# A change to a kernel

A Trainium2 kernel in Tile. Each change is traced through the code before it is run; then its result is given, and at the end why.

## The inputs

From the reference program:

~~~python
D_MODEL = 1024
BATCH = 1
SEQ = 256
DEPTH = 2
N_BRANCHES = 4
BRANCH_WIDTH = D_MODEL // N_BRANCHES
MOBA_HEADS = 4
MOBA_HEAD_DIM = BRANCH_WIDTH // MOBA_HEADS
MOBA_BLOCK = 256
MOBA_TOPK = 3
Q_BLOCK = 128
CONV_WIDTH = 3
POOL_WINDOWS = (2, 4, 8, 16)
POOL_GROUP = BRANCH_WIDTH // len(POOL_WINDOWS)
DIFF_HEADS = 4
DIFF_V_DIM = BRANCH_WIDTH // DIFF_HEADS
DIFF_QK_DIM = DIFF_V_DIM // 2
REL_BUCKETS = 32
REL_MAX_DIST = 128
N_ATTN_HEADS = MOBA_HEADS + DIFF_HEADS
N_MIX_SLICES = 10
W_IN_WIDTH = N_MIX_SLICES * BRANCH_WIDTH + N_BRANCHES * D_MODEL
D_FF_DENSE = 2816
N_EXPERTS = 8
TOP_K_EXPERTS = 2
D_FF_EXPERT = 3584
N_DENSE = (DEPTH + 1) // 2
N_MOE = DEPTH // 2
RMS_EPS = 1e-6
SUBLN_EPS = 1e-5
NEG_INF = -1e30
kernel_name = "hybrid_moba_conv_pool_diffattn_moe"
_drawn_inputs = setup_inputs
def setup_inputs(seed: int = 0) -> dict:
    key = jax.random.key(seed)
    ks = jax.random.split(key, 20)
    def nrm(k, shape, scale):
        return jax.random.normal(k, shape, jnp.float32) * scale
    return {
        "x": nrm(ks[0], (BATCH, SEQ, D_MODEL), 1.0),
        "bias_table": nrm(ks[1], (REL_BUCKETS, N_ATTN_HEADS), 0.5),
        "mix_norm_g": 1.0 + nrm(ks[2], (DEPTH, D_MODEL), 0.05),
        "w_in": nrm(ks[3], (DEPTH, D_MODEL, W_IN_WIDTH), D_MODEL ** -0.5),
        "conv_w": nrm(ks[4], (DEPTH, CONV_WIDTH, BRANCH_WIDTH), CONV_WIDTH ** -0.5),
        "pool_w": nrm(ks[5], (DEPTH, len(POOL_WINDOWS), POOL_GROUP, POOL_GROUP), POOL_GROUP ** -0.5),
        "pool_scale": 1.0 + nrm(ks[6], (DEPTH, BRANCH_WIDTH), 0.1),
        "diff_lambda": nrm(ks[7], (DEPTH, 4, DIFF_QK_DIM), 0.1),
        "diff_subln_g": 1.0 + nrm(ks[8], (DEPTH, DIFF_V_DIM), 0.05),
        "branch_proj": nrm(ks[9], (DEPTH, N_BRANCHES, BRANCH_WIDTH, D_MODEL), BRANCH_WIDTH ** -0.5),
        "w_out": nrm(ks[10], (DEPTH, D_MODEL, D_MODEL), D_MODEL ** -0.5),
        "ffn_norm_g": 1.0 + nrm(ks[11], (DEPTH, D_MODEL), 0.05),
        "dense_w1": nrm(ks[12], (N_DENSE, D_MODEL, D_FF_DENSE), D_MODEL ** -0.5),
        "dense_w3": nrm(ks[13], (N_DENSE, D_MODEL, D_FF_DENSE), D_MODEL ** -0.5),
        "dense_w2": nrm(ks[14], (N_DENSE, D_FF_DENSE, D_MODEL), D_FF_DENSE ** -0.5),
        "moe_router": nrm(ks[15], (N_MOE, D_MODEL, N_EXPERTS), D_MODEL ** -0.5),
        "moe_w1": nrm(ks[16], (N_MOE, N_EXPERTS, D_MODEL, D_FF_EXPERT), D_MODEL ** -0.5),
        "moe_w3": nrm(ks[17], (N_MOE, N_EXPERTS, D_MODEL, D_FF_EXPERT), D_MODEL ** -0.5),
        "moe_w2": nrm(ks[18], (N_MOE, N_EXPERTS, D_FF_EXPERT, D_MODEL), D_FF_EXPERT ** -0.5),
        "final_norm_g": 1.0 + nrm(ks[19], (D_MODEL,), 0.05),
    }
def setup_inputs(seed=0):
    import zlib
    import numpy as np
    out = dict(_drawn_inputs(seed))
    spreads = {}
    factors = {}
    for name, (base, spread) in spreads.items():
        noise = np.random.default_rng([zlib.crc32(name.encode()), seed]).standard_normal(out[name].shape)
        drawn = base * np.exp(spread * noise) if base else spread * noise
        out[name] = __import__('jax').numpy.asarray(drawn.astype(out[name].dtype))
    for name, factor in factors.items():
        out[name] = (out[name] * factor).astype(out[name].dtype)
    return out
~~~

## The kernel

This version passes the check below. Parts that the changes do not touch are left out, as marked.

~~~python
import math
from contextlib import ExitStack
import numpy as np
import concourse.bass as bass
import concourse.tile as tile
from concourse import mybir
F32 = mybir.dt.float32
F32R = mybir.dt.float32r
BF16 = mybir.dt.bfloat16
I32 = mybir.dt.int32
U32 = mybir.dt.uint32
AF = mybir.ActivationFunctionType
ALU = mybir.AluOpType
AX = mybir.AxisListType
PSUM = bass.MemoryType.PSUM
DRAM = bass.MemoryType.DRAM
P = 128
D = 1024
S = 256
KC = D // P
NT = S // P
DEPTH = 2
BW = 256
FF = 2816
NE = 8
FE = 3584
CHUNKS = ((0, 1024), (1024, 1024), (2048, 1024), (3072, 512))
# ... lines 28 to 34 left out
RMS_EPS = 1e-6
ROOT_D = 32.0
SUBLN_EPS = 1e-5
LAM_INIT = [0.8 - 0.6 * math.exp(-0.3 * i) for i in range(DEPTH)]
EXT = 384
RAW_BUFS = 3
SPLIT_BUFS = 3
# ... lines 42 to 48 stand in the diff
NMIX = M_CNT + 2 * S
def cap(slot):
    return SLIM if slot >= NE - NSLIM else P
def _consts():
    c = np.zeros((P, NCONST), np.float32)
    c[:, C_U:C_U + P] = np.triu(np.ones((P, P)), 1)
    c[:, C_IOTA:C_IOTA + P] = np.arange(1, P + 1)
# ... lines 56 to 58 left out
    c[:, C_CAP:C_CAP + 8] = [cap(at + 1) for at in range(NE - 1)] + [cap(0)]
    return c
def _mixer_consts():
    c = np.zeros((P, NMIX), np.float32)
    c[:, M_J:M_J + P] = np.eye(P)[::-1]
    for g, w in enumerate(POOL_WINDOWS):
# ... lines 65 to 79 left out
class Stream:
    def __init__(self, nc, split_pool, specs, raws, fine=(), whole=()):
        self.nc, self.sp, self.specs, self.raws, self.fine, self.whole = nc, split_pool, specs, raws, fine, whole
        self.freed = set()
# ... lines 84 to 86 left out
        self.nraw = 0
        self.nsplit = 0
        self.ntake = 0
    def load(self, n=1):
        for _ in range(n):
            if self.nraw == len(self.specs):
                return
# ... lines 94 to 105 stand in the diff
        t, a = self.made[self.nsplit]
        hi = self.sp.tile([P, 2048], F32R, name="whi", tag="whi")
        lo = self.sp.tile([P, 2048], F32R, name="wlo", tag="wlo")
        n = 2048 // parts
        self.open = t, a, hi, lo, [slice(q * n, (q + 1) * n) for q in range(parts)]
    def high(self, q):
        t, a, hi, lo, cols = self.open
        self.nc.scalar.copy(out=hi[:, cols[q]], in_=t[:, cols[q]])
    def low(self, q, eng=None):
        t, a, hi, lo, cols = self.open
        (eng or self.nc.vector).tensor_sub(lo[:, cols[q]], t[:, cols[q]], hi[:, cols[q]])
    def done(self):
        t, a, hi, lo, cols = self.open
        self.open = None
        self.made[self.nsplit] = (hi.rearrange("p (a b) -> p a b", a=a), lo.rearrange("p (a b) -> p a b", a=a))
        self.free(self.nsplit)
        self.nsplit += 1
        while self.nsplit in self.whole:
            self.nsplit += 1
    def free(self, i=None):
        self.freed.add(self.ntake - 1 if i is None else i)
        while self.nfree in self.freed:
            self.nfree += 1
        self.load(self.nfree + len(self.raws) - self.nraw)
    def begin(self):
        if self.open is not None or self.nsplit == len(self.specs):
            return
        self.start(4 if self.nsplit in self.fine else 1)
        for q in range(len(self.open[4])):
            self.high(q)
    def finish(self, eng=None):
        if self.open is None:
            return
        for q in range(len(self.open[4])):
            self.low(q, eng)
        self.done()
    def split(self):
        self.begin()
        self.finish()
    def ahead(self, n):
        while self.nsplit < min(self.ntake + n, len(self.specs)):
            self.split()
    def take(self, look=2):
# ... lines 149 to 152 left out
        if self.ntake - 1 in self.whole:
# ... lines 154 to 156 left out
def trunk(tc, x, bias_table, mix_norm_g, w_in, conv_w, pool_w, pool_scale, diff_lambda, diff_subln_g,
          branch_proj, w_out, ffn_norm_g, dense_w1, dense_w3, dense_w2, moe_router, moe_w1, moe_w3,
          moe_w2, final_norm_g, identity, consts, mconsts, onehot, out):
    nc = tc.nc
    ctx = ExitStack()
    with ctx:
        ctx.enter_context(tc.manual_schedule())
        cp = ctx.enter_context(tc.tile_pool(name="cp", bufs=1))
# ... lines 165 to 171 left out
        spl = ctx.enter_context(tc.tile_pool(name="spl", bufs=SPLIT_BUFS))
        np_ = ctx.enter_context(tc.tile_pool(name="np", bufs=1))
        hp = ctx.enter_context(tc.tile_pool(name="hp", bufs=1))
        sm = ctx.enter_context(tc.tile_pool(name="sm", bufs=4))
# ... lines 176 to 179 left out
        mm = nc.tensor.matmul
        def mm3(o, lhs, rhs, first, last):
            mm(o, lhsT=lhs[0], rhs=rhs[0], start=first, stop=False)
            mm(o, lhsT=lhs[0], rhs=rhs[1], start=False, stop=False)
            mm(o, lhsT=lhs[1], rhs=rhs[0], start=False, stop=last)
        def copy_act(o, i):
            nc.scalar.copy(out=o, in_=i)
        xs = cp.tile([P, NT, D], F32, name="xs")
        ident = cp.tile([P, P], F32, name="ident")
        for t in range(NT):
            for n in range(2):
                f = slice(n * 512, (n + 1) * 512)
                nc.sync.dma_start(out=xs[:, t, f], in_=x[0, t * P:(t + 1) * P, f])
# ... lines 193 to 197 left out
        mix_cols = {n: i * BW for i, n in enumerate(["qa", "ka", "va", "xb", "bb", "cb", "pc", "qd", "kd", "vd"])}
        branch_order = (2, 1, 0, 3)
        specs = []
        for l in range(DEPTH):
            specs += [win_spec(l, mix_cols[n]) for n in mix_names]
            for b in branch_order:
                gates = [win_spec(l, 10 * BW + b * D + j * 256) for j in range(4)]
                proj = [branch_proj[l, b].rearrange("(k p) n -> p k n", p=P)]
                specs += proj + gates if b == branch_order[-1] else gates + proj
            wo = w_out[l].rearrange("(k p) n -> p k n", p=P)
            specs += [wo[:, 4 * k:4 * k + 4, n * 512:(n + 1) * 512] for n in range(2) for k in range(2)]
            if l % 2 == 0:
# ... lines 210 to 213 left out
                for u in range(FF // 256 + 1):
                    if u < FF // 256:
                        specs += [up[0][u], up[1][u]]
                    if u > 0:
                        specs.append(dn[u - 1])
        st = Stream(nc, spl, specs, [(rawp, "raw")] * RAW_BUFS, range(2))
        cst = cp.tile([P, NCONST], F32, name="cst")
# ... lines 221 to 236 left out
        def small_loads(oh):
# ... lines 238 to 245 left out
            nc.gpsimd.dma_start(out=dl.rearrange("p l m d -> p (l m d)"),
                                in_=diff_lambda.rearrange("l m d -> (l m d)").partition_broadcast(P))
# ... lines 248 to 262 left out
        def new_ss():
            return sm.tile([P, 2], F32, name="ss", tag="ss")
        def split_pair(pool, shape, tag, bufs=None):
# ... lines 266 to 298 left out
        class Norm:
# ... lines 300 to 322 left out
            def low(self, t, b):
                o = self.part_of(t, b)
                nc.vector.tensor_sub(self.hT[1][o], self.h.pop((t, b)), self.hT[0][o])
# ... lines 326 to 374 left out
        def setup_bias(mx, oh):
# ... lines 376 to 382 left out
            src = bass.AP(tensor=scr.tensor, offset=scr.offset, ap=[[1, P], [EXT, 8], [1, S]])
# ... lines 384 to 419 left out
        def mixer(l, mx, nxt, mtag, spare, idle):
# ... lines 421 to 522 left out
                    on = mx.tile([P, 512], F32, name="on", tag="s2")
# ... lines 524 to 540 left out
            def pool_sums():
# ... lines 542 to 547 left out
                cn = cmx[:, M_CNT:M_CNT + 2 * S].rearrange("p (c s) -> p c s", c=2)
# ... lines 549 to 558 left out
            def pool_mm():
# ... lines 560 to 567 left out
                for c in range(2):
                    sc = vecs[:, 44 + 2 * l + c:45 + 2 * l + c]
# ... lines 570 to 582 left out
            def step():
# ... lines 584 to 602 left out
            for i in range(6):
                s = []
                s.append((lambda h=i: d_S(h)) if i < 4 else None)
                if 0 <= i - 1 < 4:
                    s.append(lambda h=i - 1: d_T(h))
                if 0 <= i - 2 < 4:
                    s.append(lambda h=i - 2: d_V(h))
                d_steps.append(s)
            d_steps.append([d_N])
            d_steps.append([None, d_NT])
            begun = nxt.first(st)
            for name in mix_names:
                w = None if begun else st.take(0)
                after = []
                if name in ("va", "vd"):
                    pt = begun.pop(0)
                    u[name] = mx.tile([P, NT, BW], F32, name=name, tag=name)
                    copy_act(u[name].rearrange("p t c -> p (t c)"), pt)
                else:
                    pt = proj_T(w)
                    p3 = pt.rearrange("p (c s) -> p c s", c=2)
                    if name == "pc":
                        copy_act(ppad[:, :, 16:], p3)
                        after.append(pool_sums)
                    elif name == "cb":
                        nc.vector.tensor_mul(upad[:, :, 2:], p3, u["xb"])
                        after.append(conv)
                    elif name == "bb":
# ... lines 631 to 633 left out
                        copy_act(y[1][0], cv)
                        nc.vector.tensor_sub(y[1][1], cv, y[1][0])
                        after.append(pool_mm)
                    else:
                        u[name] = mx.tile([P, 2, S], F32, name=name, tag=name)
                        sc = {"qa": 64 ** -0.5, "qd": 32 ** -0.5}.get(name, 1.0)
                        nc.scalar.activation(out=u[name], in_=p3, func=AF.Copy, scale=sc)
                if l == 0 and name == "vd":
                    hk[0] = setup_bias(mx, oh)
                    after.append(lambda: setup_lam(mx))
                if l == 0 and name == "kd":
                    setup_bias2(hk[0])
                step()
                for f in after:
# ... lines 648 to 653 left out
            def branch(b, w, j):
                pt = wk("bp")
                for g in range(2):
                    c = slice((2 * j + g) * P, (2 * j + g + 1) * P)
# ... lines 658 to 669 left out
            for bi, b in enumerate(branch_order[:-1]):
                tg = []
                for j in range(4):
                    tg.append(gate())
                    step()
                w = st.take(0)
                for j in range(4):
                    pt = branch(b, w, j)
                    dst = mg_at(mg, j)
                    o = dst if bi == 0 else tg[j]
                    nc.vector.scalar_tensor_tensor(out=o, in0=tg[j], scalar=1.0, in1=pt, op0=ALU.add, op1=ALU.mult)
                    if bi > 0:
                        nc.vector.tensor_add(dst, dst, tg[j])
                step()
# ... lines 684 to 688 left out
            for j in range(4):
                pt = branch(b, w, j)
                o = mx.tile([P, 512], F32, name="pj", tag="t2", bufs=5)
                copy_act(o, pt)
                pj.append(o)
            step()
            mT = split_pair(hp, [P, KC, S], mtag)
            def merged(j):
                dst, hi, lo = mg_at(mg, j), mg_at(mT[0], j), mg_at(mT[1], j)
                nc.scalar.mul(out=hi, in_=dst, mul=0.5)
                nc.vector.scalar_tensor_tensor(out=lo, in0=dst, scalar=0.5, in1=hi.bitcast(F32),
                                               op0=ALU.mult, op1=ALU.subtract)
            for j in range(4):
                g = gate()
                dst = mg_at(mg, j)
                nc.vector.scalar_tensor_tensor(out=pj[j], in0=g, scalar=1.0, in1=pj[j], op0=ALU.add, op1=ALU.mult)
                nc.vector.tensor_add(dst, dst, pj[j])
                if j < 3:
                    step()
                    idle()
                merged(j)
            step()
            return mT
        def out_proj(mT, nxt, early):
            def block(pt, w2, t, ks):
                c = slice(t * P, (t + 1) * P)
# ... lines 715 to 718 left out
            hooks = []
            for n in range(2):
                w2 = [st.take(0), st.take(0)]
                for t in range(NT):
                    pt = acc("wo")
                    for k in range(KC):
                        if n == 1 and t == 0 and k == 1:
                            nxt.scale()
                        if n == 1 and t == 0 and k == 5:
                            early.begin()
                        if n == 1 and t == 1 and k == 4:
                            early.start(4)
                            early.high(0)
                        for kk, f in hooks:
# ... lines 733 to 736 left out
                        st.ahead(2)
                    if n == 1 and t == 1:
                        nxt.close(t, n, pt, early)
                        return
                    residual(t, n, pt)
                    hooks = nxt.part(t, n)
# ... lines 743 to 749 stand in the diff
            ya = [[acc("ya") for n in range(2)] for t in range(NT)]
            gT = [None] * NU
            def up(w):
                pt = wk("ab")
                rows_T(pt, w, hT)
                return pt
            def down(i, w, t, n):
                c = slice(t * P, (t + 1) * P)
                f = slice(n * 512, (n + 1) * 512)
# ... lines 759 to 762 left out
            def g_split(g):
                gp = split_pair(fp, [P, 2, S], "g", bufs=2)
                gf = [z.rearrange("p c s -> p (c s)") for z in gp]
                copy_act(gf[0], g)
                nc.vector.tensor_sub(gf[1], g, gf[0])
                return gp
            def g_turn(g):
                pt = wk("gt")
# ... lines 771 to 800 left out
            for n in range(2):
# ... lines 802 to 805 left out
                for q in range(2):
                    st.low(2 * n + q)
            st.done()
# ... lines 809 to 817 left out
            nxt.low(0, 0)
            down(NU - 1, wl[1], 1, 1)
            nxt.close(1, 1, ya[1][1], st)
        class Route:
            def __init__(self, l, mp, gb, tag):
                self.mp, self.gb = mp, gb
# ... lines 824 to 826 left out
                self.r = sm.tile([P, NT], F32, name="rr", tag="rr", **one)
                self.lp = sm.tile([P, NT, NE], F32, name="lp", tag="lp", **one)
                self.lg = sm.tile([P, NT, NE], F32, name="lgr", tag="lgr", **one)
                self.m8 = sm.tile([P, NT, 8], F32, name="m8", tag="m8", **one)
                self.i8 = sm.tile([P, NT, 8], U32, name="i8", tag="i8", **one)
                self.fi = sm.tile([P, NT, 2], F32, name="fi", tag="fi", **one)
                self.oh = [sm.tile([P, NT, NE], F32, name=f"oh{q}", tag=f"oh{q}", **one) for q in range(2)]
                self.mkb = sm.tile([P, NT, NE], BF16, name="mkb", tag="mkb", **one)
                self.po = sm.tile([P, NT, NE], F32, name="po", tag="po", **one)
                self.sel = None
            def scale(self):
                for n in range(2):
                    nc.scalar.mul(out=self.gb[n], in_=self.gb[n], mul=ROOT_D)
            def rows(self, t, ns=range(2)):
                for n in ns:
                    f = slice(n * 512, (n + 1) * 512)
                    nc.vector.scalar_tensor_tensor(out=self.hn[:, t, f], in0=xs[:, t, f], scalar=self.r[:, t:t + 1],
                                                   in1=self.gb[n], op0=ALU.mult, op1=ALU.mult)
            def turn(self, t, n):
                pt = wk("xt")
                for k in range(4):
                    c = slice((4 * n + k) * P, (4 * n + k + 1) * P)
                    nc.tensor.transpose(pt[:, k * P:(k + 1) * P], xs[:, t, c], ident)
                xT = self.mp.tile([P, 4, P], F32, name="xT", tag="g", bufs=2)
                for q in range(2):
                    copy_act(xT[:, 2 * q:2 * q + 2, :], pt[:, q * S:(q + 1) * S].rearrange("p (k t) -> p k t", k=2))
                self.xT = xT
            def logits(self, t, n, row=None):
                pl = wk("pl")
                for k in range(4):
                    mm(pl[:, 0:NE], lhsT=self.xT[:, k, :], rhs=rt[:, 4 * n + k, :], start=k == 0, stop=k == 3)
                if row is not None:
                    self.rows(t, (n,))
                if n == 0:
                    nc.vector.tensor_copy(out=self.lp[:, t, :], in_=pl[:, 0:NE])
                else:
                    nc.vector.tensor_add(self.lg[:, t, :], pl[:, 0:NE], self.lp[:, t, :])
            def choose(self, t):
# ... lines 865 to 867 left out
                for q in range(2):
                    nc.vector.tensor_scalar(out=self.oh[q][:, t, :], in0=cst[:, C_I8:C_I8 + 8],
                                            scalar1=self.fi[:, t, q:q + 1], scalar2=None, op0=ALU.is_equal)
                nc.vector.tensor_add(self.mkb[:, t, :], self.oh[0][:, t, :], self.oh[1][:, t, :])
            def place(self, t, qs):
                if qs[0] == 0:
                    self.pp = wk("pp")
                for q in qs:
                    mm(self.pp[:, 0:NE], lhsT=upperb if q == t else onesb, rhs=self.mkb[:, q, :], start=q == 0,
                       stop=q == t)
            def placed(self, t):
                nc.vector.scalar_tensor_tensor(out=self.po[:, t, :], in0=self.pp[:, 0:NE], scalar=1.0,
                                               in1=self.mkb[:, t, :], op0=ALU.add, op1=ALU.mult)
            def select(self, place, c, base=0, ts=range(NT)):
                if ts[0] == 0:
                    self.sel = self.mp.tile([P, NT, P], F32, name="sel", tag="sel", bufs=1)
                for t in ts:
                    nc.vector.tensor_scalar(out=self.sel[:, t, :], in0=cst[:, c:c + P], scalar1=float(base),
                                            scalar2=place(t), op0=ALU.add, op1=ALU.is_equal)
                return self.sel
            def first(self, ts):
                return self.select(lambda t: self.po[:, t, 0:1], C_IOTA, 0, ts)
            def part(self, t, n):
                sumsq(t, n, self.ss[t])
                if n == 0:
                    hooks = [(3, lambda: self.turn(t, 0)), (6, lambda: self.logits(t, 0))]
                    if t == NT - 1:
                        hooks.append((6, lambda: nc.vector.tensor_mul(self.hn[:, t, 0:512], xs[:, t, 0:512], self.gb[0])))
                    return hooks
                rstd(self.ss[t], self.r[:, t:t + 1])
                def settle():
                    self.choose(t)
                    self.rows(t)
                def position():
# ... lines 902 to 908 stand in the diff
                       rhs=self.sel[:, t, :], start=t == 0 and k % 4 == 0, stop=t == NT - 1 and k % 4 == 3)
            def close(self, t, n, pt, mst):
                f = slice(0, 512)
                self.ga = ga = [acc("ga") for _ in range(2)]
                residual(t, 1, pt)
                mst.low(0)
                mst.high(1)
                mst.low(1)
                self.gather(ga, (0, 1), 0)
                sumsq(t, 1, self.ss[t])
                self.turn(t, 1)
                rstd(self.ss[t], self.r[:, t:t + 1])
                self.gather(ga, (2, 3), 0)
                self.logits(t, 1, True)
                nc.scalar.activation(out=self.hn[:, t, f], in_=self.hn[:, t, f], func=AF.Copy, scale=self.r[:, t:t + 1])
                for q in range(2, 4):
                    mst.high(q)
# ... lines 926 to 930 left out
                self.gather(ga, (7,), 0)
                self.placed(t)
                self.first(range(t, t + 1))
                for q in range(2, 4):
                    mst.low(q)
                mst.done()
# ... lines 937 to 944 stand in the diff
            def s_(name, shape, dt=F32):
                return sm.tile(shape, dt, name=name, tag=name, bufs=1)
            gt = s_("gt", [P, NT, NE])
            ci = s_("ci", [P, 1], I32)
            pos = s_("pos", [P, NE, NT])
            gts = s_("gts", [P, NE, NT])
            def gates():
                de = s_("de", [P, NT, 1])
                nc.vector.tensor_sub(de, m8[:, :, 1:2], m8[:, :, 0:1])
                nc.vector.tensor_mul(de, de, route.r.unsqueeze(2))
                ee = s_("ee", [P, NT, 1])
                nc.scalar.activation(out=ee, in_=de, func=AF.Exp, scale=ROOT_D)
                w0 = s_("w0", [P, NT, 1])
                nc.vector.tensor_scalar_add(w0, ee, 1.0)
                nc.vector.reciprocal(w0, w0)
                w1 = s_("w1", [P, NT, 1])
                nc.vector.tensor_mul(w1, ee, w0)
                for t in range(NT):
                    nc.vector.tensor_scalar_mul(gt[:, t, :], oh[0][:, t, :], w0[:, t, :])
                    nc.vector.scalar_tensor_tensor(out=gt[:, t, :], in0=oh[1][:, t, :], scalar=w1[:, t, :],
                                                   in1=gt[:, t, :], op0=ALU.mult, op1=ALU.add)
                nc.scalar.activation(out=warm, in_=mhalf, func=AF.Silu)
            def rank():
                pp = misc("pc")
                for t in range(NT):
                    mm(pp[:, 0:NE], lhsT=onesb, rhs=route.mkb[:, t, :], start=t == 0, stop=t == NT - 1)
                cn = s_("cn", [P, NE])
                nc.vector.tensor_copy(out=cn, in_=pp[:, 0:NE])
                key = s_("key", [P, NE])
                nc.vector.scalar_tensor_tensor(out=key, in0=cn, scalar=8.0, in1=cst[:, C_KEY:C_KEY + NE],
                                               op0=ALU.mult, op1=ALU.add)
                km = s_("km", [P, 8])
                ki = s_("ki", [P, 8], U32)
                nc.vector.max(out=km, in_=key)
                nc.vector.max_index(out=ki, in_max=km, in_values=key)
                kf = s_("kf", [P, 8])
                nc.vector.tensor_copy(out=kf, in_=ki)
                ei = s_("ei", [P, 8], I32)
                nc.vector.tensor_copy(out=ei, in_=kf)
# ... lines 984 to 1004 stand in the diff
                                              skip_runtime_bounds_check_because="an index among the eight counts")
            def place(s):
                return lambda t: pos[:, (s - 1) % NE, t:t + 1]
            def share(s, t):
                return gts[:, (s - 1) % NE, t:t + 1]
            def slim(s):
                return s >= NE - NSLIM
            def select(s):
                return route.select(place(s), C_IOTA2 if slim(s) else C_IOTA)
            def sel_T(sel):
                pt = misc("st")
                for t in range(NT):
                    nc.tensor.transpose(pt[:, t * P:(t + 1) * P], sel[:, t, :], ident)
                sT = mp.tile([P, NT, P], F32R, name="sT", tag="sT", bufs=4)
                copy_act(sT, pt[:, 0:S].rearrange("p (t s) -> p t s", t=2))
                return sT
            class Tokens:
# ... lines 1022 to 1027 left out
                def part(self, b, pt=None):
                    ks = slice(4 * b, 4 * b + 4)
                    if pt is None:
                        pt = misc("ga")
                        for t in range(NT):
                            route.gather({b: pt}, range(4 * b, 4 * b + 4), t)
                    i = pt.rearrange("p (k s) -> p k s", k=4)
                    if self.slim:
                        copy_act(self.x[:, ks, :], i)
                    else:
                        copy_act(self.x[:, 0, ks, :], i)
                        nc.vector.tensor_sub(self.x[:, 1, ks, :], i, self.x[:, 0, ks, :])
                def at(self, kk):
# ... lines 1041 to 1043 left out
            def up(xg, s, i, look, hooks={}):
# ... lines 1045 to 1049 left out
                for z in range(nt):
                    w = mst.take(look)
                    for k in range(ks):
                        kk = ks * z + k
                        x = xg.at(kk)
                        if slim(s):
                            for h in range(2):
                                mm(pts[0][h * SLIM:(h + 1) * SLIM, 0:hw], lhsT=x[h], rhs=w[:, k, h * hw:(h + 1) * hw],
                                   start=kk == 0, stop=kk == KC - 1)
                        else:
                            for n, pt in enumerate(pts):
                                f = slice(n * 512, (n + 1) * 512)
                                mm3(pt, x, (w[0][:, k, f], w[1][:, k, f]), kk == 0, kk == KC - 1)
                    if slim(s):
                        mst.free()
                    for f in hooks.get(z * 4 // nt, ()):
                        f()
                return [pt[:, 0:hw] for pt in pts] if slim(s) else pts
            def silu(pa):
                g = mp.tile([P, 512], F32, name="g", tag="g", bufs=2)
                nc.scalar.activation(out=g[:, 0:pa.shape[1]], in_=pa, func=AF.Silu)
                return g[:, 0:pa.shape[1]]
            def g_T(s, gs):
                if slim(s):
                    g = gs[0]
                    n = g.shape[1]
                    pt = misc("gt")
                    for q in range(n // P):
                        nc.tensor.transpose(pt[:, q * P:(q + 1) * P], g[:, q * P:(q + 1) * P], ident)
                    gp = mp.tile([P, 1024], F32, name="gf", tag="gTh")
                    copy_act(gp[:, 0:n], pt[:, 0:n])
                    return gp
                gp = split_pair(mp, [P, 1024], "gT")
                for n, g in enumerate(gs):
                    pt = misc("gt")
                    f = slice(n * 512, (n + 1) * 512)
                    for q in range(4):
                        nc.tensor.transpose(pt[:, q * P:(q + 1) * P], g[:, q * P:(q + 1) * P], ident)
                    copy_act(gp[0][:, f], pt)
                    nc.vector.tensor_sub(gp[1][:, f], pt, gp[0][:, f])
                return gp
            def down(yp, gp, s, i, look, hooks={}):
                half = CHUNKS[i][1] // 2 // P
                for z in range(half):
                    w = mst.take(look)
                    first, last = i == 0 and z == 0, i == len(CHUNKS) - 1 and z == half - 1
                    if slim(s):
                        for n in range(2):
                            f = slice(n * 512, (n + 1) * 512)
                            for h in range(2):
                                mm(yp[n][h * SLIM:(h + 1) * SLIM, :], lhsT=gp[:, z * P + h * SLIM:z * P + (h + 1) * SLIM],
                                   rhs=w[:, h, f], start=first, stop=last)
                        mst.free()
                    else:
                        for k in range(2):
                            c = slice((z + k * half) * P, (z + k * half + 1) * P)
                            for n in range(2):
                                f = slice(n * 512, (n + 1) * 512)
                                mm3(yp[n], (gp[0][:, c], gp[1][:, c]), (w[0][:, k, f], w[1][:, k, f]),
                                    first and k == 0, last and k == 1)
                    for f in hooks.get(z * 4 // half, ()):
                        f()
            def y_split(yp, n):
                ys = split_pair(mp, [P, 512], "ys")
                copy_act(ys[0], yp[n])
                nc.vector.tensor_sub(ys[1], yp[n], ys[0])
                return ys
            def scatter(s, ys, sT, n):
                f = slice(n * 512, (n + 1) * 512)
                for t in range(NT):
                    pt = misc("sc")
                    mm(pt, lhsT=sT[:, t, :], rhs=ys[0], start=True, stop=False)
                    mm(pt, lhsT=sT[:, t, :], rhs=ys[1], start=False, stop=True)
                    o = xs[:, t, f]
                    nc.vector.scalar_tensor_tensor(out=o, in0=pt, scalar=share(s, t), in1=o, op0=ALU.mult, op1=ALU.add)
            def overflow(s):
                base = cap(s)
                sel = route.select(place(s), C_IOTA, base)
# ... lines 1128 to 1132 left out
                over = spl.tile([P, 2, D], F32, name="over", tag="wlo")
                two = spl.tile([P, 4, 512], F32, name="two", tag="wlo")
                yo = over[:, 0, :]
                xo = over[:, 1, :].rearrange("p (k s) -> p k s", k=KC)
                for b in range(2):
                    pt = wk("go")
                    for t in range(NT):
                        route.gather({b: pt}, range(4 * b, 4 * b + 4), t)
                    nc.vector.tensor_copy(out=xo[:, 4 * b:4 * b + 4, :], in_=pt.rearrange("p (c s) -> p c s", c=4))
                for i in range(FE // 512):
                    ab = []
                    for w_ in (moe_w1, moe_w3):
                        pt = wk("uo")
                        for z in range(2):
                            t_ = spl.tile([P, 2048], F32, name="wo_", tag="whi")
# ... lines 1148 to 1150 left out
                            for k in range(4):
                                mm(pt, lhsT=xo[:, 4 * z + k, :], rhs=wv[:, k, :], start=z == 0 and k == 0,
                                   stop=z == 1 and k == 3)
                        ab.append(pt)
# ... lines 1155 to 1157 left out
                    pt = wk("gt")
# ... lines 1159 to 1161 left out
                    for z in range(2):
                        t_ = spl.tile([P, 2048], F32, name="wo_", tag="whi")
# ... lines 1164 to 1167 left out
                        for n in range(2):
                            f = slice(n * 512, (n + 1) * 512)
                            pt = wk("yo")
                            for k in range(2):
                                q = 2 * z + k
                                mm(pt, lhsT=go[:, q * P:(q + 1) * P], rhs=wv[:, k, f], start=k == 0, stop=k == 1)
# ... lines 1174 to 1177 left out
                for t in range(NT):
                    for n in range(2):
                        f = slice(n * 512, (n + 1) * 512)
                        pt = wk("sc")
                        mm(pt, lhsT=so[:, t * P:(t + 1) * P], rhs=yo[:, f], start=True, stop=True)
                        o = xs[:, t, f]
                        nc.vector.scalar_tensor_tensor(out=o, in0=pt, scalar=share(s, t), in1=o,
                                                       op0=ALU.mult, op1=ALU.add)
# ... lines 1186 to 1191 stand in the diff
                return psm.tile([P, 512], F32, name=name, tag="mi")
            gates()
            sel = route.sel
            sT = [None] * NE
            yps = [None] * NE
            ys = None
            prev = None
            last = len(CHUNKS) - 1
            def down_(prev, gp, hooks):
                nonlocal ys
                o = prev[0]
                if prev[1] == 0:
                    yps[o] = [psm.tile([P, 512], F32, name="y", tag=f"y{n}", bufs=1) for n in range(2)]
                down(yps[o], gp, o, prev[1], 2, hooks)
# ... lines 1206 to 1218 stand in the diff
                                overflow(o)
                    pa = up(xg, s, i, 2)
# ... lines 1221 to 1233 stand in the diff
                            scatter(o, ys, sT[o], 0)
                            ys = y_split(yps[o], 1)
                        hooks = {1: [half], 3: [lambda o=before: scatter(o, ys, sT[o], 1)]}
                    pb = up(xg, s, i, 2, hooks)
                    for g_, p_ in zip(g, pb):
                        nc.vector.tensor_mul(g_, g_, p_)
                    hooks = {}
                    if after is not None and i == 2:
                        sel = select(after)
                    if after is not None and i == last:
                        xg = Tokens(after)
                        hooks = {q: [lambda q=q: xg.part(q)] for q in range(2)}
                    if prev is not None:
                        down_(prev, gp, hooks)
                    prev = (s, i, g)
            e = ORDER[-1]
            gp = g_T(e, prev[2])
            ss = [new_ss() for _ in range(NT)]
# ... lines 1252 to 1273 stand in the diff
                                                   op0=ALU.mult, op1=ALU.add)
# ... lines 1275 to 1284 stand in the diff
                nc.scalar.activation(out=xt[:, t, 0:512], in_=xt[:, t, 0:512], func=AF.Copy, scale=rs[t])
                nc.vector.scalar_tensor_tensor(out=xt[:, t, 512:1024], in0=xs[:, t, 512:1024], scalar=rs[t],
                                               in1=gb[1], op0=ALU.mult, op1=ALU.mult)
                for n in range(2):
                    f = slice(n * 512, (n + 1) * 512)
                    nc.sync.dma_start(out=out[0, t * P:(t + 1) * P, f], in_=xt[:, t, f])
# ... lines 1291 to 1293 left out
        def moe_stream():
            def ups(w_, s, i, z):
                c0, cw = CHUNKS[i]
                a = 2048 // cw
                return lambda: of_expert(w_, s).rearrange("o (k p) n -> p (o k) n", p=P)[:, a * z:a * (z + 1), c0:c0 + cw]
            def downs(s, i, z):
                c0, cw = CHUNKS[i]
                half = cw // 2
# ... lines 1302 to 1308 stand in the diff
            specs, whole = [], set()
            work = [(s, i) for s in ORDER for i in range(len(CHUNKS))]
            def put(s, aps):
                if s >= NE - NSLIM:
                    whole.update(range(len(specs), len(specs) + len(aps)))
                specs.extend(aps)
            for n in range(len(work) + 1):
                if n < len(work):
                    s, i = work[n]
                    for w_ in (moe_w1, moe_w3):
                        put(s, [ups(w_, s, i, z) for z in range(KC * CHUNKS[i][1] // 2048)])
                if n > 0:
# ... lines 1321 to 1327 stand in the diff
            prec.close()
            raw3 = ctx.enter_context(tc.tile_pool(name="raw3", bufs=RAW3_BUFS, side="right", reuse_waits="tile"))
            mst = moe_stream()
            mst.raws += [(raw3, "raw")] * RAW3_BUFS
            mst.load()
        def nothing():
# ... lines 1334 to 1336 left out
        for l in range(DEPTH):
            here, there = tags[l % 2], tags[1 - l % 2]
            last = l == DEPTH - 1
            with tc.tile_pool(name=f"mx{l}", bufs=1) as mx:
                mT = mixer(l, mx, nxt, there, spare if last else nothing,
                           (lambda: mst.load(min(1, RAW3_BUFS - mst.nraw))) if last else nothing)
            if l % 2 == 0:
                with tc.tile_pool(name=f"fp{l}", bufs=1) as fp:
# ... lines 1345 to 1348 left out
            else:
                with (tc.tile_pool(name="mp", bufs=1, reuse_waits="tile") as mp,
                      tc.tile_pool(name="raw2", bufs=RAW2_BUFS, reuse_waits="tile") as raw2):
                    gb = []
                    for n in range(2):
                        gb.append(mp.tile([P, 512], F32, name="gb", tag=("gTh", "gTl")[n]))
                        nc.gpsimd.dma_start(out=gb[n], in_=ffn_norm_g[l, n * 512:(n + 1) * 512].partition_broadcast(P))
                    mst.raws += [(raw2, "raw")] * RAW2_BUFS + [(hp, here + "l")] + [(rawp, "raw")] * RAW_BUFS
                    mst.load(len(mst.raws) - mst.nraw)
                    route = Route(l, mp, gb, here)
                    out_proj(mT, route, mst)
                    moe(l, mp, raw2, there, mst, route, ranks)
_INS = ["x", "bias_table", "mix_norm_g", "w_in", "conv_w", "pool_w", "pool_scale", "diff_lambda", "diff_subln_g",
        "branch_proj", "w_out", "ffn_norm_g", "dense_w1", "dense_w3", "dense_w2", "moe_router", "moe_w1", "moe_w3",
        "moe_w2", "final_norm_g"]
def kernel(**inputs):
# ... lines 1365 to 1369 left out
    for name, a in named:
        arrays[f"in_{name}_dram"] = a
        args.append(nc.dram_tensor(f"in_{name}_dram", a.shape, mybir.dt.from_np(a.dtype), kind="ExternalInput").ap())
    args.append(nc.dram_tensor("out_0_dram", (1, S, D), F32, kind="ExternalOutput").ap())
# ... lines 1374 to 1377 left out
~~~

## The check

Each version is built for the chip and then run in the instruction-level simulator with its race detector on. The run must end, and the outputs must be finite and agree with the reference within bounds. A version can fail by a data race, a semaphore race, a deadlock, NaN or inf, wrong values, a read of memory that it has not written, or a refusal by the build. The simulator fills memory that was never written with NaN and refuses most reads of bytes that still belong to an earlier tile. Tile gives a tile its slot at its first write; tiles of one tag take their slots in the order in which the code first writes them, while other ready work may be reordered; a deadlock over slots is found when the kernel is built.

## Change 1, to the kernel above

~~~diff
--- before.py
+++ after.py
@@ -42,7 +42,6 @@
 RAW2_BUFS = 5
 RAW3_BUFS = 3
 NRAW = RAW3_BUFS + RAW2_BUFS + 1 + RAW_BUFS
-FINE = 2
 C_U, C_IOTA, C_IOTA2, C_I8, C_KEY, C_CAP = 0, 128, 256, 384, 392, 400
 NCONST = 408
 M_J, M_CNT = 0, 128
@@ -94,12 +93,17 @@
             ap = self.specs[self.nraw]
             ap = ap() if callable(ap) else ap
             pool, tag = self.raws[self.nraw % len(self.raws)]
-            a = ap.shape[1]
             t = pool.tile([P, 2048], F32, name="raw", tag=tag)
-            tv = t.rearrange("p (a b) -> p a b", a=a)
-            step = max(1, a // 4) if self.nraw in self.fine else a
-            for q in range(0, a, step):
-                self.nc.sync.dma_start(out=tv[:, q:q + step, :], in_=ap[:, q:q + step, :])
+            if isinstance(ap, list):
+                a = len(ap)
+                for q, piece in enumerate(ap):
+                    self.nc.sync.dma_start(out=t[:, q * 2048 // a:(q + 1) * 2048 // a], in_=piece)
+            else:
+                a = ap.shape[1]
+                tv = t.rearrange("p (a b) -> p a b", a=a)
+                step = max(1, a // 4) if self.nraw in self.fine else a
+                for q in range(0, a, step):
+                    self.nc.sync.dma_start(out=tv[:, q:q + step, :], in_=ap[:, q:q + step, :])
             self.made.append((t, a))
             self.nraw += 1
     def start(self, parts):
@@ -743,7 +747,7 @@
                     if n == 0 and t == 0:
                         st.ahead(1)
                     if n == 1 and t == 0:
-                        early.finish(nc.gpsimd)
+                        early.finish()
         def dense_ffn(fp, now, nxt):
             hT = now.hT
             NU = FF // 256
@@ -902,7 +906,7 @@
                     self.place(t, (0,))
                     self.placed(t)
                     self.first(range(t, t + 1))
-                return [(1, lambda: self.turn(t, 1)), (3, lambda: self.logits(t, 1)), (4, settle), (6, position)]
+                return [(1, lambda: self.turn(t, 1)), (3, lambda: self.logits(t, 1)), (4, settle), (7, position)]
             def gather(self, ga, ks, t):
                 for k in ks:
                     mm(ga[k // 4][:, (k % 4) * P:(k % 4 + 1) * P], lhsT=self.hn[:, t, k * P:(k + 1) * P],
@@ -937,8 +941,6 @@
                 mst.start(4)
                 for q in range(4):
                     mst.high(q)
-                    mst.low(q, nc.gpsimd)
-                mst.done()
                 self.gather(ga, range(KC), t)
         def moe(l, mp, raw2, xtag, mst, route, ranks):
             hn, m8, oh = route.hn, route.m8, route.oh
@@ -984,21 +986,25 @@
                 who = s_("who", [P, NE, NE])
                 nc.vector.tensor_tensor(out=who, in0=cst[:, C_I8:C_I8 + NE].unsqueeze(1).to_broadcast([P, NE, NE]),
                                         in1=kf.unsqueeze(2).to_broadcast([P, NE, NE]), op=ALU.is_equal)
-                for src, dst in ((route.po, pos), (gt, gts)):
+                def by_slot(dst, src):
+                    of = sm.tile([P, NE, NE], F32, name="of", tag="of", bufs=2)
+                    nc.vector.tensor_mul(of, who, src.unsqueeze(1).to_broadcast([P, NE, NE]))
+                    nc.vector.tensor_reduce(out=dst, in_=of, axis=AX.X, op=ALU.add)
+                def places():
                     for t in range(NT):
-                        of = sm.tile([P, NE, NE], F32, name="of", tag="of", bufs=2)
-                        nc.vector.tensor_mul(of, who, src[:, t, :].unsqueeze(1).to_broadcast([P, NE, NE]))
-                        nc.vector.tensor_reduce(out=dst[:, :, t], in_=of, axis=AX.X, op=ALU.add)
-                of = sm.tile([P, NE, NE], F32, name="of", tag="of", bufs=2)
-                nc.vector.tensor_mul(of, who, cn.unsqueeze(1).to_broadcast([P, NE, NE]))
-                cs = s_("cs", [P, NE])
-                nc.vector.tensor_reduce(out=cs, in_=of, axis=AX.X, op=ALU.add)
-                nc.vector.tensor_sub(cs, cs, cst[:, C_CAP:C_CAP + NE])
-                cf = s_("cf", [P, 1])
-                nc.vector.tensor_reduce(out=cf, in_=cs, axis=AX.X, op=ALU.max)
-                nc.vector.tensor_scalar_max(cf, cf, 0.0)
-                nc.vector.tensor_copy(out=ci, in_=cf)
-                return ei
+                        by_slot(pos[:, :, t], route.po[:, t, :])
+                def shares():
+                    for t in range(NT):
+                        by_slot(gts[:, :, t], gt[:, t, :])
+                def beyond():
+                    cs = s_("cs", [P, NE])
+                    by_slot(cs, cn)
+                    nc.vector.tensor_sub(cs, cs, cst[:, C_CAP:C_CAP + NE])
+                    cf = s_("cf", [P, 1])
+                    nc.vector.tensor_reduce(out=cf, in_=cs, axis=AX.X, op=ALU.max)
+                    nc.vector.tensor_scalar_max(cf, cf, 0.0)
+                    nc.vector.tensor_copy(out=ci, in_=cf)
+                return ei, (places, shares, beyond)
             def numbers(ei):
                 for s in range(1, NE):
                     ranks[s] = nc.values_load(ei[0:1, s - 1:s], engines=[mybir.EngineType.SP], min_val=0, max_val=NE - 1,
@@ -1186,6 +1192,9 @@
             xg = Tokens(ORDER[0])
             for b in range(2):
                 xg.part(b, route.ga[b])
+            for q in range(4):
+                mst.low(q)
+            mst.done()
             psac.close()
             psm = ctx.enter_context(tc.tile_pool(name="psm", bufs=2, space=PSUM, reuse_waits="tile"))
             def misc(name):
@@ -1206,13 +1215,15 @@
                 if prev[1] == last:
                     ys = y_split(yps[o], 0)
             gb = None
+            ones = s_("ones", [1, P])
+            nc.vector.memset(ones, ROOT_D)
             for at, s in enumerate(ORDER):
                 before = ORDER[at - 1] if at > 0 else None
                 after = ORDER[at + 1] if at + 1 < NE else None
                 for i in range(len(CHUNKS)):
-                    if after is None and i == last:
+                    if after is None and i == 2:
                         gb = mp.tile([P, D], F32, name="gb", tag="gTl")
-                        nc.sync.dma_start(out=gb, in_=final_norm_g.partition_broadcast(P))
+                        nc.sync.dma_start(out=gb[0:1, :], in_=final_norm_g.partition_broadcast(1))
                         top = nc.values_load(ci[0:1, 0:1], min_val=0, max_val=S)
                         with tc.If(top > 0):
                             for o in range(NE):
@@ -1221,13 +1232,22 @@
                     if prev is not None:
                         gp = g_T(prev[0], prev[2])
                     g = [silu(p_) for p_ in pa]
+                    hooks = {}
                     if at == 0 and i == 0:
-                        ei = rank()
+                        ei, (places, shares, beyond) = rank()
+                        hooks = {2: [places]}
+                    if at == 0 and i == 1:
+                        hooks = {0: [shares], 2: [beyond]}
                     if at == 0 and i == 2:
                         numbers(ei)
-                    hooks = {}
                     if i == 1:
                         sT[s] = sel_T(sel)
+                    if after is None and i == 2:
+                        for n in range(2):
+                            f = slice(n * 512, (n + 1) * 512)
+                            pt = misc("gb")
+                            mm(pt, lhsT=ones, rhs=gb[0:1, f], start=True, stop=True)
+                            copy_act(gb[:, f], pt)
                     if before is not None and i == 1:
                         def half(o=before):
                             nonlocal ys
@@ -1252,22 +1272,19 @@
             yp = yps[e]
             xt = hp.tile([P, NT, D], F32, name="xt", tag=xtag + "h")
             gb = [gb[:, n * 512:(n + 1) * 512] for n in range(2)]
-            nc.scalar.mul(out=gb[1], in_=gb[1], mul=ROOT_D)
             def last_down(n):
                 w = mst.take(0)
                 for q in range(2):
                     for h in range(2):
                         mm(yp[n][h * SLIM:(h + 1) * SLIM, :], lhsT=gp[:, q * P + h * SLIM:q * P + (h + 1) * SLIM],
-                           rhs=w[:, 2 * h + q, :], start=False, stop=q == 1)
+                           rhs=w[:, 2 * q + h, :], start=False, stop=q == 1)
             def last_scatter(n):
                 f = slice(n * 512, (n + 1) * 512)
-                yf = mp.tile([P, 512], F32, name="yf", tag=("ysh", "ysl")[n])
-                copy_act(yf, yp[n])
-                sc = []
-                for t in range(NT):
-                    pt = misc("sc")
-                    mm(pt, lhsT=sT[e][:, t, :].bitcast(F32), rhs=yf, start=True, stop=True)
-                    sc.append(pt)
+                ys = y_split(yp, n)
+                sc = [misc("sc") for t in range(NT)]
+                for z in range(2):
+                    for t in range(NT):
+                        mm(sc[t], lhsT=sT[e][:, t, :], rhs=ys[z], start=z == 0, stop=z == 1)
                 for t in range(NT):
                     o = xs[:, t, f]
                     nc.vector.scalar_tensor_tensor(out=o, in0=sc[t], scalar=share(e, t), in1=o,
@@ -1275,10 +1292,9 @@
                     sumsq(t, n, ss[t])
             last_down(0)
             last_scatter(0)
+            last_down(1)
             for t in range(NT):
-                nc.vector.scalar_tensor_tensor(out=xt[:, t, 0:512], in0=xs[:, t, 0:512], scalar=ROOT_D, in1=gb[0],
-                                               op0=ALU.mult, op1=ALU.mult)
-            last_down(1)
+                nc.vector.tensor_mul(xt[:, t, 0:512], xs[:, t, 0:512], gb[0])
             last_scatter(1)
             rs = [rstd(ss[t]) for t in range(NT)]
             for t in range(NT):
@@ -1302,7 +1318,8 @@
                 def ap():
                     w = of_expert(moe_w2, s)[:, c0:c0 + cw, :]
                     if s == ORDER[-1] and i == len(CHUNKS) - 1:
-                        return w.rearrange("o (a p) n -> p (o a) n", p=P)[:, :, z * 512:(z + 1) * 512]
+                        w = w.rearrange("o (a p) n -> p (o a) n", p=P)[:, :, z * 512:(z + 1) * 512]
+                        return [w[:, a, :] for a in (0, 2, 1, 3)]
                     r0 = z * P
                     return w.rearrange("o (a r) n -> r (o a) n", r=half)[r0:r0 + P]
                 return ap
@@ -1321,7 +1338,7 @@
                     s, i = work[n - 1]
                     put(s, [downs(s, i, z) for z in range(CHUNKS[i][1] // 2 // P)])
             early = {k + z * NRAW for k in (3, 4) for z in range(2)}
-            return Stream(nc, spl, specs, [], early | set(range(len(specs) - FINE, len(specs))), whole)
+            return Stream(nc, spl, specs, [], early, whole)
         mst = None
         def spare():
             nonlocal mst
~~~

### Trace

1. Hunks in order.
- `FINE` goes. It was used for the last two specs' fine loading.
- `load` gains a list form, one DMA per 2048/a columns of `raw`.
- `early.finish()` moves from Pool to Vector (tag `wlo`).
- `position` hook moves from 6 to 7.
- `close` drops four `low` calls and `done`. They reappear in `moe` after `xg.part`.
- `rank` is cut into `places`, `shares` and `beyond`, writing `pos`, `gts`, `ci`.
- `ones` [1,128] is added. `gb` (tag `gTl`) and the overflow block move from i == 3 to i == 2. The broadcast of `gb` is now a matmul into tag `mi`.
- The tail changes the index of `w`, uses `y_split` (tags ysh/ysl), and drops two ROOT_D factors.
- `downs` returns a list.

2. List load: does the layout still match `last_down`? `w` is [128, 4, 512], since the last chunk has 512 rows. The list holds a = 0, 2, 1, 3, each [128,512], into columns 0:512, 512:1024, 1024:1536, 1536:2048. `self.made.append((t, a))` records a = 4. The reader takes position 2q+h: (q,h) = (0,0) gives 0, (0,1) position 1 holding 2, (1,0) position 2 holding 1, (1,1) 3. The old index 2h+q gives 0, 2, 1, 3 for the same pairs. They are equal. The unpacking in `take` is among left-out lines; the recorded pair (t, 4) is what it received before.

3. Fine set: `early` still holds 3, 4, 15, 16 with NRAW = 3+5+1+3 = 12. `start(4 if self.nsplit in self.fine ...)` is unaffected for them, and the removed indices belong to the last slot's chunk, loaded through the list.

4. `early.finish()`: does Vector write the same bytes? `low` falls back to `nc.vector.tensor_sub` on SBUF F32 inputs and an F32R output. `done` follows it. The next `early.start(4)` at t == 1, k == 4 comes later in code, so `self.open` is None then.

5. Hook 7: k runs 0..7, so the hook has a trip. The hooks of part(0,1) run in n = 1, t = 1, the last block. `settle` at 4 makes `mkb` and `hn`; `position` at 7 writes `po` and `sel[:,0,:]`. The first reader is `self.gather(ga, (0, 1), 0)` in `close`, called after the k loop. The writer still precedes it. The dispatch lines are left out.

6. Delayed lows: which calls see the open split? After `mst.start(4)` and four `high`, only `self.gather(ga, range(KC), t)` remains in `close`. In `moe`, `Tokens` and two `part` calls precede `mst.low(q)` for q 0..3 and `done`. No printed `take`, `ahead` or `start` lies between; the first `take` is in `up`. The splits open here are numbers 0, 1, 2, in three slots of `whi` and of `wlo`. The third `lo` gets its slot after the earlier tiles of that tag in the same code order. Its old holder is a tile of `st`, whose reading matmuls are issued before. A Vector write waiting for those cannot hold them up, since the gathers need only `hn` and `sel`, written earlier. Deferred `done` delays the raw refill, but nothing before it needs that refill. The number of splits done at the first `take` is unchanged, so loads reach no further ahead of `numbers(ei)`.

7. `rank`: is every read after its write? `who` and `cn` are computed inside `rank`; `by_slot` closes over `who`, and `beyond` over `cn`. Shapes: `of` [128,8,8], src [128,8] unsqueezed and broadcast, reduce to [128,8]. This fits `pos[:, :, t]`, `gts[:, :, t]` and `cs`. At at = 0, i = 0, nt = 4 for 1024 columns (the line computing it is left out; the spec count KC*1024/2048 gives 4), z*4//4 takes 0..3, so hook 2 fires and writes `pos`. The first reader is `select(after)` at i = 2. At i = 1, hooks 0 and 2 write `gts` and `ci`. `gts` is first read in `scatter` with at = 1, i = 1. `ci` is read at the last slot. `before` is None at at = 0, so the later `hooks = {1: ..., 3: ...}` does not overwrite them. `ei` is returned first in the tuple and unpacked accordingly.

8. Overflow earlier: does `route.select` in it destroy a live `sel`? The last slot's `sel` is turned by `sel_T` at i == 1, so it is spent at i == 2. The previous slot's scatters, at i == 1 hooks 1 and 3, are finished too, so `ys` is free. `yps[e]` is mid-accumulation in both versions. The split tags `whi`/`wlo` are free of open splits, as the last slot is `whole`. Some of overflow's tiles are left out, and not all of its pool choices can be read; the live set printed for i == 2 (among it `xg`, `sT[s]`, one `g`, `y`, `gb`) is the same kind as at i == 3.

9. `gb` in `gTl`: could a later `g_T` take the slot? The slim branch of `g_T` uses only tag `gTh`. From i == 2 of the last slot on, all `g_T` calls are for that slim slot. So `gb` lives to the end.

10. Broadcast by matmul: lhsT `ones` [1,128] and rhs `gb[0:1, f]` [1,512], both F32 in SBUF from partition 0, K = 1, output 2 KiB = one bank. `memset` wrote ROOT_D in all 128 columns before the loop. `partition_broadcast(1)` gives [1,1024] to match the DMA target. The n = 0 copy overwrites gb[0, 0:512] after its matmul read it; n = 1 reads 512:1024, untouched. Rows 1..127 are never read before the copies write them. ScalarE reads PSUM and writes SBUF, which the Trainium skill's PSUM page allows. Tag `mi` has two slots and no open holder: `g_T` has evacuated its tile. `ones` adds 512 bytes per partition; the total cannot be formed from the printed lines.

11. Scale bookkeeping: gb now equals 32g in both halves. First half: xs * gb[0], then * rs. Second: xs * rs * gb[1]. Before, 32 entered once each by the scalar operand and by `nc.scalar.mul`. Both removals match.

12. Tail matmuls: `ys = y_split(yp, n)` yields F32R hi and lo; `sT[e]` is F32R, so the pair matches the types of `scatter`. `sc` holds two `mi` tiles in two banks. The order z0t0, z0t1, z1t0, z1t1 opens one group per bank, so no start clears the other's bits, by the PSUM page's zero region of one bank. For n = 1 the `mi` tiles wait for the n = 0 `scalar_tensor_tensor` reads, which depend on nothing later. `last_down(1)` writes the y1 bank, and the `y_split` of `last_scatter(0)` reads the y0 bank; these differ. Its `start=False` adds to the open y1 sum, and `y_split(yp, 1)` comes after it. The xt product reads xs[:, t, 0:512] after `last_scatter(0)` and before `last_scatter(1)`, which touches only 512:1024.

13. Weighing: no step reaches a fault. The riskiest new access is the first `up` reading the third split's `lo` after the deferral; `mst.low(q)` for four q and `mst.done()` before `psac.close()` close it. Next is the reordered weight, closed by `(0, 2, 1, 3)` against `2 * q + h`. The remainder is unseen overflow tiles and space for `ones`. The forecast is that the version passes.

Verdict before the run: it passes the check (chance of passing: 88 in 100).

### Result

The version passed the check. It also gave the right result on a Trainium2 chip.

## Why change 1 passed

A near version deadlocked:

~~~text
DeadlockException: Deadlock detected!
Tile sel_11551 (needed by I-11550, BassTileConditionalBlock from kernel.py::1228) is waiting for a slot of tag 'sel' (without tag= or offset=, a tile's tag is its name) of pool 'mp' (bufs=1); all of that tag's slots are held by sel_11183.
If the tiles on a line above must be live at the same time, raise bufs= for their tag or give some of them another tag.
  line 1391, in kernel: with tile.TileContext(nc) as tc:
~~~

From that version to this one:

~~~diff
--- before.py
+++ after.py
@@ -1222,5 +1222,5 @@
                 after = ORDER[at + 1] if at + 1 < NE else None
                 for i in range(len(CHUNKS)):
-                    if after is None and i == 1:
+                    if after is None and i == 2:
                         gb = mp.tile([P, D], F32, name="gb", tag="gTl")
                         nc.sync.dma_start(out=gb[0:1, :], in_=final_norm_g.partition_broadcast(1))
~~~

The fragile place is the single slot behind `self.mp.tile([P, NT, P], F32, name="sel", tag="sel", bufs=1)`. The overflow block calls `sel = route.select(place(s), C_IOTA, base)`, which needs a new tile of that tag. The last slot's own `sel` was made at `i == 2` of the slot before, and its last reader is `sT[s] = sel_T(sel)` under `if i == 1`, which stands later in the loop body than the overflow block.

With the block at `i == 1`, the conditional needs the slot before `sel_T` has been issued, while `sel_T` stands behind the conditional. The message fits this: `sel_11551`, needed by the `BassTileConditionalBlock` I-11550, waits for tag `sel` of pool `mp` (bufs=1), held by `sel_11183`. That `sel_11183` is the selection made for the last slot is likely; the message gives no more than its name.

The line that prevents it is `if after is None and i == 2:`. By then `sel_T` has run in the preceding trip, and `if after is not None and i == 2` makes no further selection in the last slot. The rule, that under `tc.manual_schedule()` the last reader of a tile of a one-slot tag must be written before a block that needs the next tile of the tag and runs on that reader's engine, comes from the message together with the code. The near version gives no program, so nothing of it reaches a chip. This version gave the right result there.

The trace in hindsight. The forecast was right. Step 8 decided it: it asked whether `route.select` in the overflow block destroys a live `sel`, and closed it with `sel_T` at `i == 1`. The near version failed on that same tile. Step 13 ranked the third split's `lo` as the riskiest access instead and left `sel` out of the ranking. No step's conclusion is found false, but two details are misstated. Step 4 calls the inputs of the subtraction F32, while `hi` is an F32R tile. Step 6 calls splits 0, 1 and 2 open, while `early.finish()` and the `mst.done()` kept in `close` have ended 0 and 1, so only number 2 is open. The left-out lines of `overflow` in step 8, the unpacking in `take` in step 2, the hook dispatch in step 5 and the space for `ones` in step 10 rested on unseen code; the build and the two passing runs settle these for this version.

To carry over. When a block that allocates from a one-slot tag is moved to an earlier trip of a loop, find the last reader of the tile now holding that slot and check that it stands before the block's new place.
